# A change to a kernel

A Trainium2 kernel in Tile. Each change is traced through the code before it is run; then its result is given, and at the end why.

## The inputs

From the reference program:

~~~python
D_MODEL = 2048
BATCH = 1
SEQ = 256
DEPTH = 2
N_A = DEPTH // 2
N_B = DEPTH - N_A
EPS = 1e-6
D_FF = 4 * D_MODEL
GLA_HEADS = 4
GLA_DK = (D_MODEL // 2) // GLA_HEADS
GLA_DV = D_MODEL // GLA_HEADS
GLA_GATE_RANK = 16
GLA_GATE_TAU = 16.0
GLA_CHUNK = 64
GLA_QK = GLA_HEADS * GLA_DK
GLA_VV = GLA_HEADS * GLA_DV
GLA_IN = 2 * GLA_QK + 2 * GLA_VV + GLA_GATE_RANK
SWA_HEAD_DIM = 64
SWA_Q_HEADS = D_MODEL // SWA_HEAD_DIM
SWA_KV_HEADS = SWA_Q_HEADS // 8
SWA_GROUP = SWA_Q_HEADS // SWA_KV_HEADS
SWA_WINDOW = 128
SWA_BLOCK = 128
kernel_name = "yoco_gla_swa_sink_hybrid"
_drawn_inputs = setup_inputs
def setup_inputs(seed: int = 0) -> dict:
    key = jax.random.key(seed)
    ks = jax.random.split(key, 20)
    n = jax.random.normal
    f = jnp.float32
    D = D_MODEL
    kvw = SWA_KV_HEADS * SWA_HEAD_DIM
    return {
        "x": n(ks[0], (BATCH, SEQ, D), f),
        "norm_mix": 1.0 + 0.02 * n(ks[1], (DEPTH, D), f),
        "norm_mlp": 1.0 + 0.02 * n(ks[2], (DEPTH, D), f),
        "mlp_w1": n(ks[3], (DEPTH, D, D_FF), f) * D ** -0.5,
        "mlp_w2": n(ks[4], (DEPTH, D_FF, D), f) * D_FF ** -0.5,
        "a_w_in": n(ks[5], (N_A, D, GLA_IN), f) * D ** -0.5,
        "a_w_g2": n(ks[6], (N_A, GLA_GATE_RANK, GLA_QK), f) * GLA_GATE_RANK ** -0.5,
        "a_b_g": 0.1 * n(ks[7], (N_A, GLA_QK), f),
        "a_g_o": 1.0 + 0.02 * n(ks[8], (N_A, GLA_DV), f),
        "a_w_o": n(ks[9], (N_A, GLA_VV, D), f) * GLA_VV ** -0.5,
        "kv_norm": 1.0 + 0.02 * n(ks[10], (D,), f),
        "kv_w_k": n(ks[11], (D, kvw), f) * D ** -0.5,
        "kv_w_v": n(ks[12], (D, kvw), f) * D ** -0.5,
        "kv_g_k": 1.0 + 0.02 * n(ks[13], (SWA_HEAD_DIM,), f),
        "b_w_q": n(ks[14], (N_B, D, SWA_Q_HEADS * SWA_HEAD_DIM), f) * D ** -0.5,
        "b_g_q": 1.0 + 0.02 * n(ks[15], (N_B, SWA_HEAD_DIM), f),
        "b_sinks": 0.5 * n(ks[16], (N_B, SWA_Q_HEADS), f),
        "b_w_o": n(ks[17], (N_B, SWA_Q_HEADS * SWA_HEAD_DIM, D), f) * D ** -0.5,
    }
def setup_inputs(seed=0):
    import zlib
    import numpy as np
    out = dict(_drawn_inputs(seed))
    spreads = {}
    factors = {'a_g_o': 5.132, 'kv_norm': 8.0, 'kv_g_k': 8.0, 'b_g_q': 8.0, 'b_sinks': 34.54}
    for name, (base, spread) in spreads.items():
        noise = np.random.default_rng([zlib.crc32(name.encode()), seed]).standard_normal(out[name].shape)
        drawn = base * np.exp(spread * noise) if base else spread * noise
        out[name] = __import__('jax').numpy.asarray(drawn.astype(out[name].dtype))
    for name, factor in factors.items():
        out[name] = (out[name] * factor).astype(out[name].dtype)
    return out
~~~

## The kernel

This version passes the check below. Parts that the changes do not touch are left out, as marked.

~~~python
from contextlib import ExitStack
import concourse.bass as bass
import concourse.tile as tile
from concourse import mybir
from concourse.masks import make_identity
from concourse._compat import with_exitstack
F32 = mybir.dt.float32
F32R = mybir.dt.float32r
I32 = mybir.dt.int32
AF = mybir.ActivationFunctionType
ALU = mybir.AluOpType
AX = mybir.AxisListType
PSUM = bass.MemoryType.PSUM
P = 128
T = 256
NT = T // P
D = 2048
KT = D // P
C = 512
NC4 = D // C
EPS = 1e-6
H = 4
DK = 256
DV = 512
RANK = 16
TAU = 16.0
GLR0 = 6144
LEVELS = (64, 32, 16, 8, 4, 2, 1)
HD = 64
NEG = -1.0e30
WS = 3
WHL = 4
WPRI = 60
QPRI = 100
LV = 2
WARM = 11
CS = 13
RS = 4
MX = 2
# ... lines 40 to 45 stand in the diff
def yoco_kernel(ctx: ExitStack, tc: tile.TileContext, x, norms, mlp_w1, mlp_w2, a_w_in, w_glr, w_gate, a_g_o, a_w_o,
                kv_w_k, kv_w_v, kv_g_k, b_w_q, b_g_q, b_sinks, b_w_o, out):
    nc = tc.nc
    const = ctx.enter_context(tc.tile_pool(name="const", bufs=1))
    xp = ctx.enter_context(tc.tile_pool(name="xp", bufs=NC4))
    actp = ctx.enter_context(tc.tile_pool(name="actp", bufs=8))
    wp = ctx.enter_context(tc.tile_pool(name="wp", bufs=2))
    sm = ctx.enter_context(tc.tile_pool(name="sm", bufs=2))
    ps = {tag: ctx.enter_context(tc.tile_pool(name=f"ps_{tag}", bufs=n, space=PSUM))
          for tag, n in (("tp", 2), ("ms", 2), ("acc", 4))}
    def bank(shape, tag, dtype=F32):
        return ps[tag].tile(shape, dtype, name=tag, tag=tag)
    def small():
        return bank([P, C], "ms")
    due, now = {}, [0]
    def later(n, fn):
        due.setdefault(now[0] + n, []).append(fn)
    def tick():
        now[0] += 1
        for fn in due.pop(now[0], ()):
            fn()
    def mm(o, l, r, start=True, stop=True, **kw):
        nc.tensor.matmul(o, lhsT=l, rhs=r, start=start, stop=stop, **kw)
    ident = const.tile([P, P], F32, name="ident")
    make_identity(nc, ident)
    identr = const.tile([P, P], F32R, name="identr")
    nc.vector.tensor_copy(out=identr, in_=ident)
    ones = const.tile([P, P], F32, name="ones")
    nc.gpsimd.memset(ones, 1.0)
    gT = const.tile([P, 5 * KT], F32, name="gT")
    dmas = []
    with tc.high_priority(offset=WPRI):
        dmas.append(nc.scalar.dma_start(out=gT, in_=norms))
    G_MIX0, G_MIX1, G_MLP0, G_MLP1, G_KV = (gT[:, KT * i:KT * (i + 1)] for i in range(5))
    idle = bank([P, P], "ms")
    for _ in range(WARM):
        mm(idle, ones, ones)
    warm = const.tile([P, 1], F32, name="warm")
    mhalf = const.tile([P, 8], F32, name="mhalf")
    nc.gpsimd.memset(mhalf, -0.5)
    def halve(ws, o=C, n=2):
        whs = [wp.tile([P, 2, C], F32R, name="wh", tag="wh", bufs=WHL) for _ in range(2)]
        wl = wp.tile([P, 4, C], F32R, name="wl", tag="wl", bufs=WS)
        with tc.high_priority(offset=WPRI):
            for k in range(0, 4, n):
                wh = whs[k // 2]
                js, ks = slice(k % 2, k % 2 + n), slice(k, k + n)
                w = ws[k // 2] if isinstance(ws, list) else ws[:, ks, :o]
                nc.scalar.copy(out=wh[:, js, :o], in_=w)
                nc.vector.tensor_sub(out=wl[:, ks, :o], in0=w, in1=wh.bitcast(F32)[:, js, :o])
        return [(whs[k // 2][:, k % 2], wl[:, k]) for k in range(4)]
    def split_w(parts, step=4):
        ws = wp.tile([P, 4, C], F32, name="ws", tag="ws", bufs=WS)
        with tc.high_priority(offset=WPRI):
# ... lines 100 to 110 left out
    def gemm_mov(src, act, evac, step=4):
        accs = []
        def run(kq):
            if kq == 0:
                accs.extend(bank([P, C], "acc") for _ in range(NT))
            halves = split_w(src(kq), step)
            ah, al, _ = act[kq]
            for k in range(4):
                wh, wl = halves[k]
                for t in reversed(range(NT)):
                    tt = slice(t * P, (t + 1) * P)
                    st, sp = kq == 0 and k == 0, kq == 3 and k == 3
                    mm(accs[t], ah[:, k, tt], wh, st, False, skip_group_check=True)
                    mm(accs[t], ah[:, k, tt], wl, False, False, skip_group_check=True)
                    mm(accs[t], al[:, k, tt], wh, False, sp, skip_group_check=True)
                if k == 1:
                    tick()
            tick()
            if kq == 3:
                for t in reversed(range(NT)):
                    evac(t, accs[t])
        return run
    def gemm_sta(src, act, evac, widths=(P, P, P, P), first=None):
        nf = len(widths)
        accs = []
        def run(kq):
            if kq == 0:
                accs.extend(bank([P, 2, T], "acc") for _ in range((nf + 1) // 2))
            halves = first(kq, src(kq)[0]) if first else split_w(src(kq))
            ah, al, _ = act[kq]
            for k in range(4):
                wh, wl = halves[k]
                order = [(u, f) for f in range(nf) for u in (0, 2, 1)]
                if first and kq == k == 0:
                    order = [(u, f) for u in range(3) for f in range(nf)]
                for u, f in order:
                    w, a = ((wh, ah), (wh, al), (wl, ah))[u]
                    mm(accs[f // 2][:widths[f], f % 2, :], w[:, f * P:f * P + widths[f]], a[:, k],
                       kq == k == u == f % 2 == 0, kq == k == 3 and u == 1, skip_group_check=True)
                if k == 1:
                    tick()
            tick()
            if kq == 3:
                for b, acc in enumerate(accs):
                    evac(b, acc)
        return run
    wide_tags = [("acc",) * 4, ("tp", "ms", "tp", "ms")]
    def gemm_wide(src, act, evac):
# ... lines 159 to 161 left out
        def run(kq):
            if kq == 0:
                accs.extend(bank([P, 2, T], tag) for tag in tags)
            halves = split_w(src(kq))
            ah, _, a = act[kq]
            order = [(k, f) for k in range(4) for f in range(4)]
            if kq == 0:
                order = [(k, 2 * h + f) for h in range(2) for k in range(4) for f in range(2)]
            for i, (k, f) in enumerate(order):
                wh, wl = (w[:, f * P:(f + 1) * P] for w in halves[k])
                mm(accs[f].rearrange("p u t -> p (u t)"), wh, a[:, k].rearrange("p u t -> p (u t)"),
                   kq == 0 and k == 0, False, skip_group_check=True)
                mm(accs[f][:, 1], wl, ah[:, k], False, kq == 3 and k == 3, skip_group_check=True)
                if i == 7:
                    tick()
            tick()
            if kq == 3:
                for f in range(4):
                    evac(f, accs[f])
        return run
    class Seven:
        def __init__(self, block, act, es, wx, wy=None):
            self.at, self.act, self.wx, self.banks = block, act, wx, {}
            self.es, self.wy = es, wy
        def block(self, i, j):
            return self.at(i, j).rearrange("(k p) n -> p k n", p=P)
        def use(self, b):
            if b in self.banks:
                return self.banks[b], False
            self.banks[b] = bank([P, C], "tp" if b == "D" else "acc")
            return self.banks[b], True
        def load(self, i, j, ws=None):
            if ws is None:
                ws = wp.tile([P, 4, C], F32, name="ws", tag="ws", bufs=WS)
# ... lines 196 to 198 left out
        def load_x(self, i, j, more=True):
            with tc.high_priority(offset=WPRI):
                for n in range(2):
                    o, a = self.wx[n], self.block(i, j)[:, 2 * n:2 * n + 2]
                    if more:
# ... lines 204 to 233 left out
        def run(self, after, order="1 21 3 7 31 e 5 20 30 6 2 4"):
            self.late = "a" in order
            for step in order.split():
                if step == "a":
                    after["a"](self.banks["A"])
                elif len(step) == 2:
                    i, j = int(step[0]), int(step[1])
                    self.plain(i, j, *("EF" if j else "AC"))
                else:
                    (self.ef if step == "e" else getattr(self, "p" + step))(after)
        def p1(self, after):
# ... lines 245 to 247 left out
            after["p1"](p)
# ... lines 249 to 251 left out
        def p7(self, after):
            b12 = self.load(0, 1)
            with tc.high_priority(offset=WPRI):
                nc.vector.tensor_add(out=b12, in0=b12, in1=self.y)
            after["p7"](self.product("C", self.op(3), b12))
        def ef(self, after):
            after["ef"](self.banks["E"], self.banks["F"])
        def p5(self, after):
            p = self.product("D", self.op(0), self.wx)
            self.load_x(1, 1)
            after["p5"](p)
        def p6(self, after):
            after["p56"](self.product("D", self.op(1), self.wx))
        def p2(self, after):
# ... lines 266 to 272 left out
        def p4(self, after):
            after["c"](self.product("C", self.token(1, 1), self.wx))
    def go_all(run):
        for kq in range(4):
            run(kq)
# ... lines 278 to 280 left out
    def scaled(act, kt, src, gcol):
        ah, al, _ = act
        h = nc.scalar.activation(out=ah[:, kt], in_=src, func=AF.Copy, scale=gcol)
        l = nc.vector.scalar_tensor_tensor(out=al[:, kt], in0=src, scalar=gcol, in1=ah.bitcast(F32)[:, kt],
# ... lines 285 to 289 left out
    def along(rb, r):
        pt = small()
# ... lines 292 to 295 left out
        nc.scalar.copy(out=rb, in_=pt[:, :T])
# ... lines 297 to 303 left out
    def first_piece(c, ap):
        act0.append(new_act())
        ws = wp.tile([P, 4, C], F32, name="ws", tag="ws", bufs=WS)
        whs = [wp.tile([P, 2, C], F32R, name="wh", tag="wh", bufs=WHL) for _ in range(2)]
        wl = wp.tile([P, 4, C], F32R, name="wl", tag="wl", bufs=WS)
# ... lines 309 to 324 left out
        def cast(k):
            with behind(last):
                wh = whs[k // 2][:, k % 2]
                h = nc.scalar.copy(out=wh, in_=ws[:, k])
# ... lines 329 to 339 left out
        else:
# ... lines 341 to 349 left out
            with behind([tail[nc.scalar]]):
                last[:] = [nc.scalar.copy(out=warm, in_=ones[:, 0:1])]
        with tc.high_priority(offset=WPRI):
# ... lines 353 to 359 left out
    gp = ga.enter_context(tc.tile_pool(name="gp", bufs=1))
# ... lines 361 to 364 left out
    def square_x(c):
        if c % 2 == 0:
            sqx.append(actp.tile([P, 2, 4, T], F32, name="sqx", tag="act"))
        nc.scalar.activation(out=sqx[c // 2][:, c % 2], in_=xt[c], func=AF.Square)
# ... lines 369 to 374 left out
    def norm_x():
        pt = small()
# ... lines 377 to 380 left out
    def rstd_x():
        for c in range(NC4):
            later(2 + c // 2, lambda c=c: square_x(c))
        later(5, sum_x)
        later(9, norm_x)
        later(10, lambda: along(rb, rstd))
        later(10, lambda: nc.scalar.mul(out=rbq, in_=rb, mul=DK ** -0.5))
    g2 = ga.enter_context(tc.tile_pool(name="g2", bufs=2))
# ... lines 389 to 409 left out
    def load_gate():
        wg = g2.tile([P, 1024], F32, name="wg", tag="mlev")
        nc.gpsimd.dma_start(out=wg, in_=w_gate)
        nc.scalar.copy(out=wgh, in_=wg)
        nc.vector.tensor_sub(out=wgl, in0=wg, in1=wgh.bitcast(F32))
    def glr(acc, n):
        ws = wp.tile([P, KT, P], F32, name="ws", tag="ws", bufs=WS)
        with tc.high_priority(offset=WPRI):
            nc.sync.dma_start(out=ws, in_=w_glr.rearrange("(k p) n -> p k n", p=P))
        for j in range(2):
            js = slice(8 * j, 8 * j + 8)
            wh = wp.tile([P, 8, P], F32R, name="wh", tag="wh", bufs=WHL)
            with tc.high_priority(offset=WPRI):
                nc.scalar.copy(out=wh, in_=ws[:, js])
# ... lines 424 to 430 left out
        def evac():
            z = g2.tile([P, T], F32, name="z", tag="og")
            nc.scalar.copy(out=z, in_=acc[:, 1])
# ... lines 434 to 436 left out
            nc.scalar.copy(out=zin, in_=z)
            nc.vector.tensor_sub(out=zin[32:64], in0=z[32:64], in1=zin.bitcast(F32)[32:64])
        later(n, evac)
# ... lines 440 to 456 left out
    def cumsum(c2):
# ... lines 458 to 461 left out
        nc.scalar.copy(out=two(bT[c2 // 2], c2 % 2), in_=bp)
# ... lines 463 to 468 left out
    def level(s, hp):
# ... lines 470 to 483 left out
        later(LV, lambda: level_gram(s, hp, m))
# ... lines 485 to 505 left out
    def cross(hp):
# ... lines 507 to 514 left out
        def gram():
# ... lines 516 to 519 left out
            nc.scalar.copy(out=AT[:, 2, 2 * hp:2 * hp + 2], in_=gp_)
        later(LV, gram)
    w_in = a_w_in[0]
    def gemm_k(c, first=None):
        def evac_k(b, acc):
            def scale():
                nc.vector.tensor_mul(out=two(kTt[c], b), in0=acc.rearrange("p c (t n) -> p c t n", t=NT), in1=rb4)
            later(9 if c == 0 else 1, scale)
# ... lines 528 to 532 left out
    def levels(hp, n):
        later(4, lambda: diag(hp))
        for i, s in enumerate(LEVELS):
            later(n + 2 * i, lambda s=s: level(s, hp))
        later(n + 2 * len(LEVELS), lambda: cross(hp))
    run = gemm_k(0, first=first_piece)
    for c in range(NC4):
        if c == NC4 - 1:
            rstd_x()
        run(c)
    later(3, load_gate)
    glr(bank([P, 2, T], "tp"), 5)
    for hh in range(2):
        for t in range(NT):
            later(6 + 4 * hh + 2 * t, lambda t=t, hh=hh: gate(t, hh))
    for c2 in range(4):
        later(CS + c2, lambda c2=c2: cumsum(c2))
# ... lines 550 to 555 left out
    def mix(h, t, act):
# ... lines 557 to 562 left out
        junk = sm.tile([P, C], F32, name="junk", tag="junk", bufs=1)
        ov = sm.tile([P, 2], F32, name="ov", tag="ov")
        nc.scalar.activation(out=junk, in_=op, func=AF.Square, accum_out=ov[:, 0:1])
# ... lines 566 to 570 left out
        nc.scalar.copy(out=oh, in_=og)
        nc.vector.tensor_sub(out=ol, in0=og, in1=oh.bitcast(F32))
        def flip():
            tt = slice(0, P) if t == 0 else slice(T - 1, P - 1, -1)
            for src, dst in ((oh, act[0]), (ol, act[1])):
                tp = bank([P, 4, P], "tp", F32R)
                for k in range(4):
                    nc.tensor.transpose(out=tp[:, k, :], in_=src[:, k * P:(k + 1) * P], identity=identr)
                nc.scalar.copy(out=dst[:, :, tt], in_=tp.bitcast(F32))
        later(MX + (h > 1), flip)
    def combinations(os, bs, us, es, sf):
        ua, ub = us
        sub = lambda o, i, j: nc.vector.tensor_sub(out=o, in0=i, in1=j)
        sub(es[:, 0], ua[:, :, P:], ub[:, :, P:])
        sub(es[:, 1], ua[:, :, :P], es[:, 0])
        sub(sf[:, 0], ub[:, :, :P], es[:, 1])
        sub(sf[:, 1], ua[:, :, :P], ua[:, :, P:])
        for o, e in zip(os, (es[:, 0], es[:, 1], sf[:, 0], sf[:, 1])):
            nc.scalar.copy(out=o[:, 0, bs], in_=e)
            sub(o[:, 1, bs], e, o.bitcast(F32)[:, 0, bs])
    xh, comb = {}, {}
    def normed(b, *cs):
        bs = slice(2 * b, 2 * b + 2)
        us = []
        for c in cs:
# ... lines 596 to 602 left out
            ah, al, _ = xh[c]
            nc.scalar.copy(out=ah[:, bs], in_=u)
            nc.vector.tensor_sub(out=al[:, bs], in0=u, in1=ah.bitcast(F32)[:, bs])
            us.append(u)
# ... lines 607 to 613 left out
        combinations(comb["es"], bs, us, *(g2.tile([P, 2, 2, P], F32, name="xe", tag="ol") for _ in range(2)))
    def seven_vr(h):
        wx = [wx0, g2.tile([P, 2, C], F32, name="wx1", tag="mlev")]
        z = Seven(lambda i, j: w_in[i * C:(i + 1) * C, (2048, 4096)[j] + h * C:][:, :C], xh, comb["es"], wx)
        add = lambda o, i, j: nc.vector.tensor_add(out=o, in0=i, in1=j)
        sub = lambda o, i, j: nc.vector.tensor_sub(out=o, in0=i, in1=j)
        v = g2.tile([P, C], F32, name="vp", tag="vp", bufs=1)
        for t in range(NT):
            vs[h, t] = g2.tile([P, DV], F32, name="v", tag="v", bufs=4)
            gs[h, t] = g2.tile([P, DV], F32, name="g", tag="g", bufs=4)
        x11, x21, x12, x22 = vs[h, 0], vs[h, 1], gs[h, 0], gs[h, 1]
# ... lines 625 to 627 left out
        ef = []
        def p56(p):
            add(v, p, v)
            add(x12, ef[0], v)
            silu(x12)
            sub(x22, v, x22)
            add(x22, ef[1], x22)
            silu(x22)
            sub(x21, x21, v)
        z.run({"p1": lambda p: nc.scalar.mul(out=v, in_=p, mul=-1.0), "p7": lambda p: nc.scalar.copy(out=x22, in_=p),
               "ef": lambda e, f: ef.extend((e, f)), "p5": lambda p: nc.scalar.copy(out=x21, in_=p), "p56": p56,
               "a": lambda p: nc.scalar.copy(out=x11, in_=p), "c": lambda p: add(x21, p, x21)},
# ... lines 640 to 645 left out
    for h in range(H):
        def evac_v(t, acc, h=h):
            v = g2.tile([P, DV], F32, name="v", tag="v", bufs=4)
            nc.scalar.activation(out=v, in_=acc, func=AF.Copy, scale=rstd[:, t:t + 1])
            vs[h, t] = v
        def evac_r(t, acc, h=h):
            g = g2.tile([P, DV], F32, name="g", tag="g", bufs=4)
# ... lines 653 to 655 left out
        if h < 2:
            if h == 2 - 1:
                for n, fn in ((6, (0, 0, 1)), (8, (1, 0, 1)), (11, (0, 2)), (12, (1, 2)), (13, (0, 3)), (14, (1, 3))):
                    later(n, lambda fn=fn: normed(*fn))
# ... lines 660 to 663 left out
        for t in range(NT):
            later(2 + t, lambda h=h, t=t: mix_head(h, t))
    xs = [None] * NC4
    def turn_x(c):
        tps = [bank([P, 4, P], "tp") for _ in range(NT)]
        for t in range(NT):
            src = xt[c][:, :, :P]
            if t:
                src = g2.tile([P, 4, P], F32, name="xr", tag="og")
                nc.scalar.copy(out=src, in_=xt[c][:, :, T - 1:P - 1:-1])
# ... lines 674 to 676 left out
        for t in range(NT):
            nc.scalar.copy(out=xs[c][:, t], in_=tps[t].rearrange("p k n -> p (k n)"))
    def back(c, b):
        tp = bank([P, 2, NT, P], "tp")
        for j in range(2):
            for t in range(NT):
                nc.tensor.transpose(out=tp[:, j, t], in_=xs[c][:, t, (2 * b + j) * P:(2 * b + j + 1) * P],
                                    identity=ident)
        return tp.rearrange("p j t n -> p j (t n)")
    def operands(acts, gains, c, b):
        tp = back(c, b)
        for a, g in zip(acts, gains):
            if b == 0:
                a[c] = new_act()
            for j in range(2):
                kt = 2 * b + j
                scaled(a[c], kt, tp[:, j], g[:, c * 4 + kt:c * 4 + kt + 1])
    def add_to(c, acts, gains, sq, r, last=NC4 - 1):
        def evac(t, acc):
# ... lines 696 to 698 left out
            junk = sm.tile([P, C], F32, name="junk", tag="junk", bufs=1)
            nc.scalar.activation(out=junk, in_=xs[c][:, t], func=AF.Square, accum_out=sq[:, t, c:c + 1])
            if t == 0:
                for b in range(2):
                    later(1 + b, lambda b=b: operands(acts, gains, c, b))
                if c == last:
                    later(1, lambda: rstd_of(r, sq))
# ... lines 706 to 712 left out
    def residual(w, act, gains, first=False, room=None):
        sq, r = new_norm()
        acts = [{} for _ in gains]
        evacs = [add_to(c, acts, gains, sq, r, 2 if room else 3) for c in range(NC4)]
        runs = [gemm_mov(piece(w, c * C), act, evacs[c]) for c in range(NC4)]
        if first:
            for c in range(2):
                later(1 + 2 * c, lambda c=c: turn_x(c))
# ... lines 721 to 723 left out
        if first:
            for c in (2, 3):
                later(c, lambda c=c: turn_x(c))
        es = []
        if room:
            for b in range(2):
                later(COMB[b], lambda b=b: combine_act(es, act, b, room))
# ... lines 731 to 736 left out
        v, wx = room["v"](), room["wx"]()
        x11, x21, x12, x22 = (xs[c][:, t] for c in (2, 3) for t in range(NT))
        add = lambda o, p: nc.vector.tensor_add(out=o, in0=p, in1=o)
        sub = lambda o, p: nc.vector.tensor_sub(out=o, in0=o, in1=p)
        def p56(p):
# ... lines 742 to 744 left out
            sub(x21, v)
# ... lines 746 to 749 left out
        zs.run({"p1": lambda p: nc.scalar.mul(out=v, in_=p, mul=-1.0), "p7": lambda p: sub(x22, p),
                "ef": lambda e, f: (add(x12, e), add(x22, f)), "p5": lambda p: add(x21, p), "p56": p56,
# ... lines 752 to 754 left out
    def combine_act(es, act, b, room):
        bs = slice(2 * b, 2 * b + 2)
        if not es:
            pair = actp.tile([P, 2, 2, 4, P], F32R, name="cmb", tag="act")
            es.extend([pair[:, i] for i in range(2)] + room["es"]())
        us = []
        for c in range(2):
            u = room["u"]()
            nc.vector.tensor_add(out=u, in0=act[c][0].bitcast(F32)[:, bs], in1=act[c][1].bitcast(F32)[:, bs])
            us.append(u)
        combinations(es, bs, us, *(room["e"]() for _ in range(2)))
    (actm,), rm = residual(a_w_o[0], acto, (G_MLP0,), True, {
        "v": lambda: g2.tile([P, C], F32, name="vp", tag="vp", bufs=1),
        "wx": lambda: [wx0, g2.tile([P, 2, C], F32, name="wx1", tag="mlev")],
        "es": lambda: [g2.tile([P, 2, 4, P], F32R, name="cmb1", tag="mlev"),
                       wgh.rearrange("p (a k n) -> p a k n", a=2, k=4)],
        "u": lambda: g2.tile([P, 2, T], F32, name="xu", tag="oh"),
        "e": lambda: g2.tile([P, 2, 2, P], F32, name="xe", tag="ol")})
    ga.close()
    def mlp(w1, w2, act, r, gains):
        mx = ExitStack()
        mp = mx.enter_context(tc.tile_pool(name="mp", bufs=2))
        rb = sm.tile([P, T], F32, name="rb", tag="rb")
        later(RS + 2, lambda: along(rb, r))
        rb2 = twice(rb)
        sq, nr = new_norm() if gains else (None, None)
        acts = [{} for _ in gains]
        wide_tags.sort()
        vs = [mp.tile([P, C], F32, name=f"v{n}", bufs=1) for n in range(2)]
        dp = mx.enter_context(tc.tile_pool(name="dp", bufs=1, space=bass.MemoryType.DRAM))
        kept = [dp.tile([P, 2, 2, 4, P], F32, name=f"kept{i}") for i in range(2)]
        room = {"u": lambda: mp.tile([P, 2, T], F32, name="m", tag="m"),
                "e": lambda: mp.tile([P, 2, 2, P], F32, name="e", tag="e")}
        def new_sums():
            pairs = [actp.tile([P, 2, 2, 4, P], F32R, name="cmb", tag="act") for _ in range(2)]
            return pairs, [a[:, i] for a in pairs for i in range(2)]
        def form_sums(pairs, es, b):
            combine_act(es, act, b, room)
            if b:
                for a, o in zip(pairs, kept):
                    nc.sync.dma_start(out=o, in_=a.bitcast(F32))
        def fetch_sums(pairs):
            for a, o in zip(pairs, kept):
                with tc.high_priority(offset=WPRI):
                    nc.gpsimd.dma_start(out=a.bitcast(F32), in_=o)
        def two_columns(col, es, hs, put):
            x = mp.tile([P, 4, C], F32, name="wx", tag="wx")
            add = lambda o, i, j: nc.vector.tensor_add(out=o, in0=i, in1=j)
            sub = lambda o, i, j: nc.vector.tensor_sub(out=o, in0=i, in1=j)
            h, ef = {}, []
            def relu(o, i, t):
                nc.scalar.activation(out=o, in_=i, func=AF.Relu, scale=r[:, t:t + 1])
            def turn(j, t, h):
                tp = bank([P, 4, P], "tp")
                for k in range(4):
# ... lines 810 to 822 stand in the diff
                later(1, lambda: turn(1, 0, x12))
                sub(x22, v, x22)
# ... lines 825 to 831 stand in the diff
            def p4(p):
                add(h["21"], p, h["21"])
                relu(h["21"], h["21"], 1)
                later(1, lambda: turn(0, 1, h["21"]))
# ... lines 836 to 857 stand in the diff
                mm(pt[:, i:i + 1], ident, ones[:, 0:1])
        def new_ops():
            pairs = [actp.tile([P, 2, 2, 4, P], F32R, name="ops", tag="act") for _ in range(2)]
            return [t[:, i] for t in pairs for i in range(2)] + \
                [mp.tile([P, 2, 4, P], F32R, name=f"op{i}", bufs=1) for i in range(3)]
        def combine(op, odd, uf):
            ua, ub = uf[0], uf.get(1)
            def half(i, a):
                nc.scalar.copy(out=op[i][:, 0], in_=a)
                nc.vector.tensor_sub(out=op[i][:, 1], in0=a, in1=op[i].bitcast(F32)[:, 0])
            def less(a, b):
                e = mp.tile([P, 4, P], F32, name="e", tag="e")
                nc.vector.tensor_sub(out=e, in0=a, in1=b)
                return e
            if not odd:
                half(0, ua[:, :, :P])
                half(6, less(ua[:, :, :P], ua[:, :, P:]))
                return
            e = less(ua[:, :, P:], ub[:, :, P:])
            s = less(ua[:, :, :P], e)
            half(4, e)
            half(2, less(ub[:, :, :P], s))
            half(5, s)
            half(1, ub[:, :, :P])
            half(3, ub[:, :, P:])
        def seven(w, n, op, us, g, acts, gains, sq, nr):
            c0, c1 = 2 * n, 2 * n + 1
            x11, x21, x12, x22 = (xs[c][:, t] for c in (c0, c1) for t in range(NT))
            v = vs[n]
            def block(i, j):
                return w[i * C:(i + 1) * C, (c0 + j) * C:(c0 + j + 1) * C]
            def load(pool, tag, bufs, i, j):
                ws = pool.tile([P, 4, C], F32, name=tag, tag=tag, bufs=bufs)
                with tc.high_priority(offset=WPRI):
                    nc.sync.dma_start(out=ws, in_=block(i, j).rearrange("(k p) n -> p k n", p=P))
                return ws
            def more(ws, i, j):
                with tc.high_priority(offset=WPRI):
                    nc.gpsimd.dma_start(out=ws, in_=block(i, j).rearrange("(k p) n -> p k n", p=P), accum_op=ALU.add)
            banks = {}
            def use(b):
                if b in banks:
                    return banks[b], False
                banks[b] = bank([P, C], "ms" if b in "EF" else "acc")
                return banks[b], True
            def product(b, o, ws):
                p, st = use(b)
                halves = halve(ws)
                for k in range(4):
                    wh, wl = halves[k]
                    mm(p, op[o][:, 0, k], wh, st and k == 0, False, skip_group_check=True)
# ... lines 909 to 912 left out
            def plain(i, j, b0, b1, apart=False):
                halves = split_w([block(i, j)])
                ah, al, _ = us[i]
                ps_ = [use(b) for b in (b0, b1)]
                order = [(k, t) for k in range(4) for t in range(NT)]
                for n, (k, t) in enumerate(sorted(order, key=lambda kt: kt[1]) if apart else order):
                    wh, wl = halves[k]
                    p, st = ps_[t]
                    tt = slice(t * P, (t + 1) * P)
                    mm(p, ah[:, k, tt], wh, st and k == 0, False, skip_group_check=True)
                    mm(p, ah[:, k, tt], wl, False, False, skip_group_check=True)
                    mm(p, al[:, k, tt], wh, False, k == 3, skip_group_check=True)
# ... lines 925 to 927 left out
            sub = lambda o, p: nc.vector.tensor_sub(out=o, in0=o, in1=p)
            def send(c, t, b=0, k=4, queue=nc.scalar if n == 0 else nc.sync):
                if c not in left:
                    left[c] = mp.tile([P, 4, T], F32, name="xt", tag="u")
                tp = bank([P, 4, P], ("tp", "ms")[t * n])
                for j in range(k):
                    nc.tensor.transpose(out=tp[:, j, :], in_=xs[c][:, t, (b + j) * P:(b + j + 1) * P], identity=ident)
                o, r, tt = left[c][:, b:b + k, t * P:(t + 1) * P], c * C + b * P, slice(t * P, (t + 1) * P)
                nc.scalar.copy(out=o, in_=tp[:, :k])
                queue.dma_start(out=out[r:r + k * P, tt].rearrange("(k p) t -> p k t", p=P), in_=o)
            def done(c):
                if not gains:
                    for t in range(NT):
                        later(2 + t, lambda t=t: send(c, t))
                    return
                for t in range(NT):
                    junk = sm.tile([P, C], F32, name="junk", tag="junk", bufs=1)
                    nc.scalar.activation(out=junk, in_=xs[c][:, t], func=AF.Square, accum_out=sq[:, t, c:c + 1])
                turn.append(c)
                for b in range(2):
                    later(2 + b if n else 4 + b if c == c1 else 9 + 2 * b, lambda b=b: operands(acts, gains, c, b))
                if len(turn) == NC4:
                    later(1, lambda: rstd_of(nr, sq))
            x = load(mp, "wx", 2, 0, 0)
            p = product("A", 0, x)
            more(x, 0, 1)
            if g == 0:
                nc.scalar.mul(out=v, in_=p, mul=-1.0)
            else:
                sub(v, p)
            plain(2, 1, "E", "F")
            y = load(mp, "wy", 1, 1, 1)
            product("E", 2, y)
            plain(3, 1, "E", "F")
            add(x12, banks["E"])
            add(x22, banks["F"])
            b12 = load(wp, "ws", WS, 0, 1)
            with tc.high_priority(offset=WPRI):
                nc.vector.tensor_add(out=y, in0=y, in1=b12)
            p = product("D", 4, x)
            more(x, 1, 1)
            add(x21, p)
            sub(x22, product("C", 6, y))
            for i in (2, 3):
                plain(i, 0, "A", "C", i == 2)
            add(v, product("D", 5, x))
            if g == 3:
                add(x12, v)
                add(x22, v)
                done(c1)
                sub(x21, v)
            b21 = load(wp, "ws", WS, 1, 0)
            with tc.high_priority(offset=WPRI):
                nc.vector.tensor_add(out=x, in0=x, in1=b21)
            product("A", 1, b21)
            add(x11, banks["A"])
            if g == n + 2 == 3 and not gains:
                p, _ = use("C")
                halves = halve(x)
                for b in range(2):
                    bs = slice(b * T, (b + 1) * T)
                    for k in range(4):
                        wh, wl = (w[:, bs] for w in halves[k])
                        mm(p[:, bs], op[3][:, 0, k], wh, False, False, skip_group_check=True)
                        mm(p[:, bs], op[3][:, 0, k], wl, False, False, skip_group_check=True)
                        mm(p[:, bs], op[3][:, 1, k], wh, False, k == 3, skip_group_check=True)
                    tick()
                    add(x21[:, bs], p[:, bs])
                send(c0, 0)
                for b in range(2):
                    send(c0, 1, 2 * b, 2, nc.scalar if b else nc.sync)
                return
            add(x21, product("C", 3, x))
            if g == 3:
                done(c0)
        turn, left = [], {}
        for g in range(4):
            w = w2[g * D:(g + 1) * D]
            us, op, uf = {}, None, {}
            op = new_ops()
            sums, es = new_sums()
            if g:
                fetch_sums(sums)
                for c in range(2):
                    uf[c] = mp.tile([P, 4, T], F32, name="u", tag="u")
                def put_uf(c, tt, tp, uf=uf):
# ... lines 1014 to 1020 stand in the diff
                later(RS + 3, lambda: pause(2))
                for c in range(2):
                    ms = {}
                    def evac_u(f, acc, c=c, ms=ms, uf=uf, op=op):
                        if f % 2 == 0:
                            ms[0] = mp.tile([P, 2, T], F32, name="m", tag="m")
                        if f == 0:
                            uf[c] = mp.tile([P, 4, T], F32, name="u", tag="u")
                        m, j = ms[0], f % 2
                        nc.scalar.copy(out=m[:, j], in_=acc[:, 1])
                        nc.vector.tensor_add(out=m[:, j], in0=acc[:, 0], in1=m[:, j])
                        if j == 0:
                            return
                        bs = slice(f - 1, f + 1)
                        nc.vector.scalar_tensor_tensor(out=m, in0=m, scalar=0.0, in1=rb2, op0=ALU.max, op1=ALU.mult)
                        nc.scalar.activation(out=uf[c][:, bs], in_=m, func=AF.Square)
                        if f == 3:
                            combine(op, c, uf)
                    go_all(gemm_wide(piece(w1, c * C), act, evac_u))
            def put_us(j, tt, tp, us=us):
                c = 3 - j
# ... lines 1042 to 1051 stand in the diff
        mx.close()
        return acts, nr
    (actk, actq), rstd = mlp(mlp_w1[0], mlp_w2[0], actm, rm, (G_KV, G_MIX1))
    sa = ExitStack()
    sp = sa.enter_context(tc.tile_pool(name="sp", bufs=1))
    s2 = sa.enter_context(tc.tile_pool(name="s2", bufs=2))
    own = sp.tile([P, P], F32, name="own")
    nc.gpsimd.memset(own, 1.0)
    nc.gpsimd.affine_select(out=own, in_=own, compare_op=ALU.is_ge, fill=0.0, base=0, pattern=[[-1, P]],
                            channel_multiplier=1)
    bias0 = sp.tile([P, P], F32, name="bias0")
    nc.gpsimd.memset(bias0, 0.0)
    nc.gpsimd.affine_select(out=bias0, in_=bias0, compare_op=ALU.is_ge, fill=NEG, base=0, pattern=[[-1, P]],
                            channel_multiplier=1)
    ownT = sp.tile([P, P], F32, name="ownT")
    nc.gpsimd.memset(ownT, 1.0)
    nc.gpsimd.affine_select(out=ownT, in_=ownT, compare_op=ALU.is_ge, fill=0.0, base=0, pattern=[[1, P]],
                            channel_multiplier=-1)
    prevT = sp.tile([P, P], F32, name="prevT")
    nc.gpsimd.tensor_sub(out=prevT, in0=ones, in1=ownT)
    nsink = sp.tile([P, 32], F32, name="nsink")
    nc.gpsimd.dma_start(out=nsink, in_=b_sinks.broadcast_to([P, 32]))
    nc.gpsimd.tensor_scalar(out=nsink, in0=nsink, scalar1=-1.0, scalar2=None, op0=ALU.mult)
    gk = sp.tile([P, 2, HD], F32, name="gk")
    nc.gpsimd.dma_start(out=gk[:, 0], in_=kv_g_k.rearrange("(o n) -> o n", o=1).broadcast_to([P, HD]))
    nc.gpsimd.dma_start(out=gk[:, 1], in_=b_g_q.broadcast_to([P, HD]))
    gkq = sp.tile([P, 1, HD], F32, name="gkq")
    later(4, lambda: nc.vector.scalar_tensor_tensor(out=gkq[:, 0], in0=gk[:, 0], scalar=HD ** -0.5, in1=gk[:, 1],
                                                    op0=ALU.mult, op1=ALU.mult))
    def rows(m, n):
        return m.rearrange("p (o n) -> p o n", o=1).broadcast_to([P, n, P])
    kh = sp.tile([P, 4, NT, P], F32R, name="kh")
    kl = sp.tile([P, 4, NT, P], F32R, name="kl")
    vv = sp.tile([P, NT, 4, HD], F32, name="vv")
    def head_norm(acc, n, t):
        sq = s2.tile([P, n, HD], F32, name="hsq", tag="hsq")
        nc.scalar.activation(out=sq, in_=acc, func=AF.Square, scale=rstd[:, t:t + 1])
        hv = s2.tile([P, 2, 8], F32, name="hv", tag="hv")
        nc.vector.tensor_reduce(out=hv[:, 0, :n], in_=sq, axis=AX.X, op=ALU.add)
        rsqrt(hv[:, 1, :n], hv[:, 0, :n], hv[:, 0, :n], 1.0 / HD, n)
        return hv[:, 1, :n]
    def flip(src, n, dst):
        for i in range(0, n, 4):
            tp = bank([P, 4, P], "tp", F32R)
            for j in range(4):
                nc.tensor.transpose(out=tp[:, j, :], in_=src(i + j), identity=identr)
            nc.scalar.copy(out=dst(i), in_=tp.bitcast(F32))
    def evac_kv(t, acc):
        a = acc.rearrange("p (h d) -> p h d", d=HD)
        rq = head_norm(a[:, 0:4], 4, t)
        rq = rq.rearrange("p (n o) -> p n o", o=1).broadcast_to([P, 4, HD])
        kn = s2.tile([P, 4, 1, HD], F32, name="kn", tag="kn")
# ... lines 1104 to 1109 left out
        nc.scalar.copy(out=khl[:, 0], in_=kn2)
        nc.vector.tensor_sub(out=khl[:, 1], in0=kn2, in1=khl.bitcast(F32)[:, 0])
        later(5 + t, lambda: flip(lambda i: khl[:, i // 4, i % 4].rearrange("p a d -> p (a d)"), 8,
# ... lines 1113 to 1116 left out
    def evac_q2(g):
        def evac(t, acc):
            a = acc.rearrange("p (h d) -> p h d", d=HD)
            qhl = s2.tile([P, 8, 2, HD], F32R, name="qhl", tag="qhl")
            with tc.high_priority(offset=QPRI):
                nc.scalar.copy(out=qhl[:, :, 0], in_=a)
# ... lines 1123 to 1126 left out
            later(SQ[t], lambda: flip(lambda i: qhl[:, i].rearrange("p a d -> p (a d)"), 8, lambda i: q[:, i:i + 4]))
            qTs[g, t] = q, f
        return evac
    def scores(g, t, sc):
        q = qTs[g, t][0]
        n = 4 if t == 0 else 2
        for i in range(0, 8, n):
# ... lines 1134 to 1141 left out
            else:
                nc.scalar.copy(out=d, in_=pt[:, :, 0])
# ... lines 1144 to 1160 left out
        with tc.high_priority(offset=QPRI):
# ... lines 1162 to 1164 left out
    def masked(t, sc):
        scp = sc.rearrange("p (a f) n -> p f a n", f=2)
        pos = []
        for f in range(2):
            tp = bank([P, 4, P], "tp")
            for p in range(4):
                nc.tensor.transpose(out=tp[:, p, :], in_=scp[:, f, p], identity=ident)
            po = s2.tile([P, 4, P], F32, name="po", tag="po")
            if t == 0:
                nc.scalar.copy(out=po, in_=tp)
                pos.append(((po, 0),))
            else:
                pv = s2.tile([P, 4, P], F32, name="pv", tag="pv")
                for o, m in ((po, ownT), (pv, prevT)):
                    nc.vector.tensor_mul(out=o, in0=tp, in1=rows(m, 4))
                pos.append(((po, 1), (pv, 0)))
        return pos
    def weighted(g, t, pos):
        if acta[g] is None:
            acta[g] = new_act()
        ah, al, _ = acta[g]
# ... lines 1186 to 1189 left out
        tt = slice(t * P, (t + 1) * P)
        nc.scalar.copy(out=ah[:, :, tt], in_=ops)
        nc.vector.tensor_sub(out=al[:, :, tt], in0=ops, in1=ah.bitcast(F32)[:, :, tt])
    def attend(g):
# ... lines 1194 to 1200 left out
        for t in range(NT):
            steps = (lambda t=t: a(t), lambda t=t: divide(sc[t], sums[t]), lambda t=t: b(t),
                     lambda t=t: weighted(g, t, pos[t]))
            for n, step in zip(ATT, steps):
                later(n[t], step)
# ... lines 1206 to 1208 left out
    (actm,), rm = residual(b_w_o[0], acta, (G_MLP1,), False, {
        "v": lambda: s2.tile([P, C], F32, name="vp", tag="hsq"),
        "wx": lambda: [s2.tile([P, 2, C], F32, name="wx", tag="sc") for _ in range(2)],
        "es": lambda: [s2.tile([P, 2, 4, P], F32R, name="cmb1", tag="qTt") for _ in range(2)],
# ... lines 1213 to 1232 left out
def kernel(**inputs):
# ... lines 1234 to 1240 left out
    for name, a in _layout(inputs).items():
        arrays[f"in_{name}_dram"] = a
        args.append(nc.dram_tensor(f"in_{name}_dram", a.shape, _mybir.dt.from_np(a.dtype), kind="ExternalInput").ap())
    for i, (shape, dtype) in enumerate(_OUTS):
        dt = _mybir.dt.from_np(_np.dtype(dtype))
        args.append(nc.dram_tensor(f"out_{i}_dram", shape, dt, kind="ExternalOutput").ap())
# ... lines 1247 to 1250 left out
~~~

## The check

Each version is built for the chip and then run in the instruction-level simulator with its race detector on. The run must end, and the outputs must be finite and agree with the reference within bounds. A version can fail by a data race, a semaphore race, a deadlock, NaN or inf, wrong values, a read of memory that it has not written, or a refusal by the build. The simulator fills memory that was never written with NaN and refuses most reads of bytes that still belong to an earlier tile. Tile gives a tile its slot at its first write; tiles of one tag take their slots in the order in which the code first writes them, while other ready work may be reordered; a deadlock over slots is found when the kernel is built.

## Change 1, to the kernel above

~~~diff
--- before.py
+++ after.py
@@ -40,6 +40,7 @@
 COMB = (1, 3)
 ORDERS = "1 21 3 7 31 e 5 20 30 6 2 4", "21 1 31 3 7 e 5 20 30 6 2 4"
 KEEP = 5, 7
+OPS = 7, 9
 SQ = (3, 2)
 ATT = (5, 3), (9, 6), (10, 8), (11, 10)
 @with_exitstack
@@ -810,13 +811,17 @@
                     nc.tensor.transpose(out=tp[:, k, :], in_=h[:, k * P:(k + 1) * P], identity=ident)
                 put(j, slice(t * P, (t + 1) * P), tp)
             def p1(p):
-                h["v"], h["22"] = hs()
+                h["v"] = hs("v")
                 nc.scalar.mul(out=h["v"], in_=p, mul=-1.0)
+            def p7(p):
+                h["22"] = hs("22")
+                nc.scalar.copy(out=h["22"], in_=p)
             def p5(p):
-                h["21"], h["12"] = hs()
+                h["21"] = hs("p5")
                 nc.scalar.copy(out=h["21"], in_=p)
             def p56(p):
-                v, x21, x12, x22 = (h[i] for i in ("v", "21", "12", "22"))
+                x12, x21 = hs("12"), hs("21")
+                v, x22, x5, h["21"] = h["v"], h["22"], h["21"], x21
                 add(v, p, v)
                 add(x12, ef[0], v)
                 relu(x12, x12, 0)
@@ -825,7 +830,7 @@
                 add(x22, ef[1], x22)
                 relu(x22, x22, 1)
                 later(2, lambda: turn(1, 1, x22))
-                sub(x21, x21, v)
+                sub(x21, x5, v)
             def p2(p):
                 relu(h["v"], p, 0)
                 later(1, lambda: turn(0, 0, h["v"]))
@@ -836,22 +841,21 @@
             z = Seven(lambda i, j: w1[i * C:(i + 1) * C, col[j]:col[j] + C], act, es,
                       [x[:, 2 * i:2 * i + 2] for i in range(2)],
                       lambda: mp.tile([P, 4, C], F32, name="wy", tag="wy", bufs=1))
-            z.run({"p1": p1, "p7": lambda p: nc.scalar.copy(out=h["22"], in_=p),
-                   "ef": lambda e, f: ef.extend((e, f)), "p5": p5, "p56": p56, "a": p2, "c": p4}, "1 21 3 31 5 7 20 e 6 2 30 a 4")
+            z.run({"p1": p1, "p7": p7, "ef": lambda e, f: ef.extend((e, f)), "p5": p5, "p56": p56, "a": p2, "c": p4},
+                  "1 21 3 7 5 31 20 e 6 2 30 a 4")
         def h_ops():
-            n = iter(range(2))
-            def more():
-                h = mp.tile([P, 2, C], F32, name="h", tag=f"op{next(n)}", bufs=1)
-                return h[:, 0], h[:, 1]
-            return more
+            hs = [mp.tile([P, 2, C], F32, name="h", tag=f"op{i}", bufs=1) for i in range(2)]
+            at = {"v": (0, 0), "22": (0, 1), "p5": (1, 0), "21": (1, 0), "12": (1, 1)}
+            return lambda n: hs[at[n][0]][:, at[n][1]]
         def h_rest():
-            n = iter(range(2))
-            def more():
-                if next(n) == 0:
-                    return tuple(mp.tile([P, C], F32, name="h", tag="m") for _ in range(2))
-                h = mp.tile([P, 2, C], F32, name="h", tag="u")
-                return h[:, 0], h[:, 1]
-            return more
+            hs = []
+            def at(n):
+                if n == "p5":
+                    return small()
+                if n == "12":
+                    hs.append(mp.tile([P, 2, C], F32, name="h", tag="u"))
+                return hs[0][:, int(n == "12")] if hs else mp.tile([P, C], F32, name="h", tag="m")
+            return at
         def pause(n):
             pt = small()
             for i in range(n):
@@ -1014,7 +1018,7 @@
                     nc.scalar.activation(out=uf[c][:, :, tt], in_=tp, func=AF.Square)
                 two_columns([g * D + c * C for c in range(2)], es, h_ops(), put_uf)
                 for odd in range(2):
-                    later(3 + odd, lambda odd=odd, op=op, uf=uf: combine(op, odd, uf))
+                    later(OPS[odd], lambda odd=odd, op=op, uf=uf: combine(op, odd, uf))
             else:
                 for b in range(2):
                     later(KEEP[b], lambda b=b, sums=sums, es=es: form_sums(sums, es, b))
@@ -1042,10 +1046,9 @@
                 if c not in us:
                     us[c] = new_act()
                 ah, al, _ = us[c]
-                u = mp.tile([P, 4, P], F32, name="e", tag="e")
                 nc.scalar.activation(out=ah[:, :, tt], in_=tp, func=AF.Square)
-                nc.scalar.activation(out=u, in_=tp, func=AF.Square)
-                nc.vector.tensor_sub(out=al[:, :, tt], in0=u, in1=ah.bitcast(F32)[:, :, tt])
+                nc.scalar.activation(out=tp, in_=tp, func=AF.Square)
+                nc.vector.tensor_sub(out=al[:, :, tt], in0=tp, in1=ah.bitcast(F32)[:, :, tt])
             two_columns([g * D + c * C for c in (3, 2)], es, h_rest(), put_us)
             for n in range(2):
                 seven(w, n, op, us, g, acts, gains, sq, nr)
~~~

### Trace

1. The hunks, in diff order.
 - `OPS = 7, 9` is a new pair of tick delays.
 - `p1`, `p7`, `p5`, `p56`: each result now asks `hs(name)` for its own buffer. `p7` becomes a function that takes "22" at step 7.
 - `sub(x21, x5, v)`: source and destination may now differ.
 - Step order goes from "1 21 3 31 5 7 20 e 6 2 30 a 4" to "1 21 3 7 5 31 20 e 6 2 30 a 4".
 - `h_ops`: two tiles, tags op0 and op1, with a map of halves.
 - `h_rest`: "v" and "22" in tag m, "p5" in a PSUM bank of tag ms, "12" and "21" in one tile of tag u.
 - `combine` for g > 0 moves from delays 3, 4 to 7, 9.
 - `put_us`: the SBUF tile of tag e goes; the square is written back into the PSUM tile `tp`.

2. Names in `h_ops`. Step 1 writes hs[0][:,0] ("v") and step 7 writes hs[0][:,1] ("22"). Step 5 writes hs[1][:,0] ("p5"). At step 6, "12" is hs[1][:,1] and "21" is hs[1][:,0], the same bytes as `x5`. `sub(x21, x5, v)` is then an exact in-place subtraction, as it was before. Each tile is 2*512*4 = 4096 bytes, equal to `op{i}`'s 2*4*128*4, so the slot size is unchanged.

3. Names in `h_rest`. Calls come in the order "v", "22", "p5", "12", "21". For "v" and "22", `hs` is empty, so each gets an m tile. "p5" returns `small()`. "12" appends the u tile and returns [:,1]; "21" finds `hs` filled and returns [:,0]. Could "21" be asked first? `x12, x21 = hs("12"), hs("21")` evaluates left to right, so no. Every view is [P, C].

4. Values in `p56`. The tuple `v, x22, x5, h["21"] = h["v"], h["22"], h["21"], x21` evaluates its right side first, so `x5` is the old p5 buffer and `h["21"]` becomes the new one. Then v = p - p1, x12 = E + v, x22 = v - p7 + F, x21 = p5 - v. `p4` adds to `h["21"]`, which is now SBUF data written by the `sub`. The algebra matches the removed lines.

5. Operand legality of the PSUM "p5". `nc.scalar.copy(out=h["21"], in_=p)` reads PSUM bank D and writes another PSUM bank, both fp32; the Trainium skill's PSUM page allows ScalarE both, with 4-byte writes. `sub(x21, x5, v)` has one PSUM input, `x5`, with `v` in SBUF. The page warns that a second PSUM tensor input reads as zeros; that cannot occur here, since `v` comes from tag m.

6. In-place square. `tp` is `bank([P, 4, P], "tp")`, F32. ScalarE reads it into `ah`, then rewrites the identical elements, then VectorE reads `tp` with `ah` from SBUF: again one PSUM input. Does the write spoil a later transpose of that slot? The next tile is written by `nc.tensor.transpose` over all four blocks, and a ScalarE write changes no accumulation bits. A ScalarE/VectorE bank conflict is ruled out by tracked dependencies on the tile.

7. The ms slots. There are two. The p5 bank lives from step 5 to the `sub` in step 6. Other users are `along`, `pause`, the wide GEMM, and E/F of `seven`. `pause` is due at RS+3 = 7 ticks of g = 0, inside its two wide GEMMs (two ticks per quarter, 16 in all), and the wide accumulators are evacuated by kq 3. `Seven` itself uses "tp" for D and "acc" otherwise. `seven`'s E and F come after step 6 in the code. Even one extra transient user would have a second slot. No cycle.

8. Step order. Step 7 needs `self.y`; does it exist? Step 7 still stands after 3, and the default order "1 21 3 7 31 ..." also puts it directly there; the body of `p3` is left out. Step 7 first uses bank C and must precede plain 20, which adds to C; 7 < 20 holds, so `p7` still copies M7 alone. Step 5 opens D and 6 extends it, with 5 < 6. Step 31 touches only E and F and still precedes "e". `p5` calls `load_x(1, 1)` after its product, and the next `self.wx` consumer is 6, so moving 5 ahead of 31 swaps no wx loads. The acc slots are still taken A, E, F, C.

9. The tp slots. D holds one from step 5 to 6. The turns of the previous columns are due one tick after `p4` at the latest, so they use the other slot or come earlier. The turns of this call start after `p56`, when D has had its last reader. No cycle.

10. The delayed `combine`. It reads uf[0] and uf[1], written by turns due at most one tick after the first call's end; delays 7 and 9 are later than that. op[4] and op[5] share tags op0/op1 with the h tiles, whose last readers are those turns, so order within the tag is kept. Is it early enough for `seven`'s `product("A", 0, x)`? The second `two_columns` has seven products and four plains before it. With one tick per product and two per plain, that is 15. The tick lines are left out, but even one tick per step gives 11, above 9.

11. Tag u is the tight place: two slots, uf[0] and uf[1], and the third tile is `h_rest`'s. It used to be written at step 5; does it now meet `combine(1)` still pending? It is first written by `add(x12, ef[0], v)` at step 6. With products at one tick and plains at two, the count is 1, 3, 4, 5, 6, 8, 10 after steps 1, 21, 3, 7, 5, 31, 20, so 7 falls in 31 and 9 in 20, ahead of 6. With one tick per plain the count would be only 8 at step 6, and `combine(1)` would be emitted after the u write. Even then `combine` needs no output of `p56`, so no data cycle follows, though an in-order slot wait would be a risk. The tick lines in `Seven` are left out. `gemm_mov`, with the same 24 matmuls per block as `plain`, ticks twice; this favours the first count. At g = 0, `combine` runs inside `evac_u`, so the question does not arise.

12. The act slots. `ops` pairs now get their first write at 7/9 instead of 3/4, still before `us`, whose first write follows `p56`'s turns under the count of step 11. The order ops, then us is kept. Tag e loses `put_us` and keeps `combine`'s two live tiles e and s in two slots. Tag m holds v and 22 in two slots; `form_sums` (KEEP 5, 7) and `evac_u` have finished with it by then.

13. Forecast. Names, values, legality, banks and order all close. The riskiest new access is the u tile written at step 6 behind the later `combine(1)`. The delay `OPS = 7, 9` puts `combine(1)` before `p56` if `plain` ticks as `gemm_mov` does. The remaining doubt is a slot deadlock there. A pass is the likelier outcome.

Verdict before the run: it passes the check (chance of passing: 81 in 100).

### Result

The version passed the check. It also gave the right result on a Trainium2 chip.

## Why change 1 passed

A near version deadlocked:

~~~text
DeadlockException: Deadlock detected!
Tile wy_6153 (needed by I-6154, InstDMACopy from kernel.py::889) is waiting for a slot of tag 'wy' (without tag= or offset=, a tile's tag is its name) of pool 'mp' (bufs=1); all of that tag's slots are held by wy_5863.
Tile e_5639 (needed by I-5640, InstTensorTensor from kernel.py::867) is waiting for a slot of tag 'e' (without tag= or offset=, a tile's tag is its name) of pool 'mp' (bufs=2); all of that tag's slots are held by e_5637, h_5575.
Tile h_5684 (needed by I-5686, InstTensorTensor from kernel.py::803) is waiting for a slot of tag 'u' of pool 'mp' (bufs=2); all of that tag's slots are held by u_5118, u_5119.
[cut]
~~~

From that version to this one:

~~~diff
--- before.py
+++ after.py
@@ -818,9 +818,9 @@
                 nc.scalar.copy(out=h["22"], in_=p)
             def p5(p):
-                h["21"] = hs("21")
+                h["21"] = hs("p5")
                 nc.scalar.copy(out=h["21"], in_=p)
             def p56(p):
-                h["12"] = hs("12")
-                v, x21, x12, x22 = (h[i] for i in ("v", "21", "12", "22"))
+                x12, x21 = hs("12"), hs("21")
+                v, x22, x5, h["21"] = h["v"], h["22"], h["21"], x21
                 add(v, p, v)
                 add(x12, ef[0], v)
@@ -831,5 +831,5 @@
                 relu(x22, x22, 1)
                 later(2, lambda: turn(1, 1, x22))
-                sub(x21, x21, v)
+                sub(x21, x5, v)
             def p2(p):
                 relu(h["v"], p, 0)
@@ -846,8 +846,15 @@
         def h_ops():
             hs = [mp.tile([P, 2, C], F32, name="h", tag=f"op{i}", bufs=1) for i in range(2)]
-            at = {"v": (0, 0), "22": (0, 1), "21": (1, 0), "12": (1, 1)}
+            at = {"v": (0, 0), "22": (0, 1), "p5": (1, 0), "21": (1, 0), "12": (1, 1)}
             return lambda n: hs[at[n][0]][:, at[n][1]]
         def h_rest():
-            return lambda n: mp.tile([P, C], F32, name="h", tag={"21": "e", "12": "u"}.get(n, "m"))
+            hs = []
+            def at(n):
+                if n == "p5":
+                    return small()
+                if n == "12":
+                    hs.append(mp.tile([P, 2, C], F32, name="h", tag="u"))
+                return hs[0][:, int(n == "12")] if hs else mp.tile([P, C], F32, name="h", tag="m")
+            return at
         def pause(n):
             pt = small()
~~~

Likely weakest place: `combine(1)` for g > 0 keeps two tiles of tag `e` live, `e` and then `s`, in a tag with two slots. That holds because `h_rest` gives "p5" `return small()`, a PSUM bank that `sub(x21, x5, v)` finishes with, and puts the final "21" beside "12" in one tile of tag `u`. No h buffer takes an `e` slot.

The near version gave "21" tag `e`. Its h_5575, written at step 5, had to last through p56, p4 and a turn. The message shows the result: e_5639 waits on slots held by e_5637 and h_5575. The ids, tile 5637 and then tile 5639 with its I-5640, fit `less` for e, then s. `combine(1)` could not finish with `uf`, so u_5118 and u_5119 stayed held and h_5684, needed by the `add` I-5686 (by its ids `add(x12, ef[0], v)`), could not start. Likely the work that would free h_5575 stands behind that add; the message is cut and does not print that edge. The wy wait is likely downstream.

The deciding rule, which the message shows at work: a tag's slots free only after the last access of their tiles.

The trace in hindsight. The forecast was right. Step 12 decides it, with step 3: tag `e` holds no h buffer beside e and s, and "p5" sits in PSUM. Step 6 is too narrow where it says that the next `tp` tile is written by a transpose, since `Seven` also takes its D bank from `tp` and fills it with products; step 7's list of `ms` users leaves out `send`. Neither changes the result. Step 11's doubt, whether `combine(1)` is traced before p56, is settled by the near version's ids: I-5640 in `less` precedes I-5686 in `add`, and that version has the same delays and step order. Recounted with two ticks per plain, the count stands at 1, 3, 4, 5, 6, 8, 10 after 1, 21, 3, 7, 5, 31, 20, so 7 and 9 fall in 31 and 20. Steps 8, 10 and 11 rested on left-out lines of `Seven`. The pass also bears out the ms, tp and act slot claims of steps 7, 9 and 12 for this build.

To carry over. When a change moves a long-lived buffer to another pool tag, count the tiles of that tag that a later step needs live at once, and check that freeing the buffer does not depend on that step.
